# Background work order and load placement in the MLP up-projection loop, with the down-projection phase enabled

A Trainium2 kernel in Tile, reviewed for correctness before it was run.

## The reference

~~~python
import math
import jax, jax.numpy as jnp
from jax import lax
import numpy as np
D_MODEL = 1024
BATCH = 1
SEQ = 2048
DEPTH = 1
MLA_HEADS = 4
MLA_NOPE = 128
MLA_ROPE = 64
MLA_V = 128
Q_LORA = D_MODEL // 4
KV_LORA = D_MODEL // 8
MLA_QK = MLA_NOPE + MLA_ROPE
MLA_WIDTH = MLA_HEADS * MLA_V
DIFF_HEADS = 4
DIFF_D = 64
DIFF_V = 2 * DIFF_D
DIFF_QK_WIDTH = DIFF_HEADS * 2 * DIFF_D
DIFF_WIDTH = DIFF_HEADS * DIFF_V
MIX_WIDTH = MLA_WIDTH + DIFF_WIDTH
IN_WIDTH = Q_LORA + KV_LORA + MLA_ROPE + 2 * DIFF_QK_WIDTH + DIFF_WIDTH
SPLITS = (Q_LORA, Q_LORA + KV_LORA, Q_LORA + KV_LORA + MLA_ROPE,
          Q_LORA + KV_LORA + MLA_ROPE + DIFF_QK_WIDTH,
          Q_LORA + KV_LORA + MLA_ROPE + 2 * DIFF_QK_WIDTH)
D_FF = 4 * D_MODEL
N_BUCKETS = 32
MAX_DISTANCE = 128
ROPE_THETA = 10000.0
EPS = 1e-6
Q_BLOCK = 128
kernel_name = "hybrid_mla_diffattn_encoder_layer"
def _rmsnorm(x, w):
    x32 = x.astype(jnp.float32)
    y = x32 * lax.rsqrt(jnp.mean(x32 * x32, axis=-1, keepdims=True) + EPS)
    return (y * w.astype(jnp.float32)).astype(x.dtype)
def _rotate_half(x):
    x1, x2 = jnp.split(x, 2, axis=-1)
    return jnp.concatenate([-x2, x1], axis=-1)
def _rope_tables(seq, dtype):
    inv = ROPE_THETA ** (-jnp.arange(0, MLA_ROPE, 2, dtype=jnp.float32) / MLA_ROPE)
    ang = jnp.arange(seq, dtype=jnp.float32)[:, None] * inv[None, :]
    ang = jnp.concatenate([ang, ang], axis=-1)
    return jnp.cos(ang).astype(dtype), jnp.sin(ang).astype(dtype)
def _t5_bucket(rel):
    half = N_BUCKETS // 2
    ret = jnp.where(rel > 0, half, 0)
    n = jnp.abs(rel)
    max_exact = half // 2
    large = max_exact + (jnp.log(jnp.maximum(n, 1).astype(jnp.float32) / max_exact)
                         / math.log(MAX_DISTANCE / max_exact)
                         * (half - max_exact)).astype(jnp.int32)
    large = jnp.minimum(large, half - 1)
    return ret + jnp.where(n < max_exact, n, large)
def _query_blocks(q):
    b, s = q.shape[:2]
    qb = q.reshape((b, s // Q_BLOCK, Q_BLOCK) + q.shape[2:])
    return jnp.moveaxis(qb, 1, 0)
def _merge_blocks(o):
    o = jnp.moveaxis(o, 0, 1)
    return o.reshape((o.shape[0], o.shape[1] * o.shape[2]) + o.shape[3:])
def _mla_attention(q, k, v):
    scale = MLA_QK ** -0.5
    def one(qblk):
        s = jnp.einsum('bqhd,bkhd->bhqk', qblk, k).astype(jnp.float32) * scale
        p = jax.nn.softmax(s, axis=-1).astype(v.dtype)
        return jnp.einsum('bhqk,bkhd->bqhd', p, v)
    return _merge_blocks(lax.map(one, _query_blocks(q)))
def _diff_attention(q, k, v, rel_bias, lam):
    seq = q.shape[1]
    scale = DIFF_D ** -0.5
    kpos = jnp.arange(seq, dtype=jnp.int32)
    starts = jnp.arange(seq // Q_BLOCK, dtype=jnp.int32) * Q_BLOCK
    table = rel_bias.astype(jnp.float32)
    def one(args):
        qblk, start = args
        qpos = start + jnp.arange(Q_BLOCK, dtype=jnp.int32)
        bucket = _t5_bucket(kpos[None, :] - qpos[:, None])
        bias = jnp.moveaxis(table[bucket], -1, 0)
        s = jnp.einsum('bqhmd,bkhmd->bmhqk', qblk, k).astype(jnp.float32) * scale + bias
        p = jax.nn.softmax(s, axis=-1)
        a = p[:, 0] - lam * p[:, 1]
        return jnp.einsum('bhqk,bkhd->bqhd', a.astype(v.dtype), v)
    return _merge_blocks(lax.map(one, (_query_blocks(q), starts)))
def setup_inputs(seed: int = 0) -> dict:
    key = jax.random.key(seed)
    ks = jax.random.split(key, 24)
    f32 = jnp.float32
    def w(k, shape, fan_in):
        return jax.random.normal(k, shape, f32) * fan_in ** -0.5
    def gain(k, shape):
        return 1.0 + 0.02 * jax.random.normal(k, shape, f32)
    L = DEPTH
    return {
        "x": jax.random.normal(ks[0], (BATCH, SEQ, D_MODEL), f32),
        "attn_norm_w": gain(ks[1], (L, D_MODEL)),
        "w_in": w(ks[2], (L, D_MODEL, IN_WIDTH), D_MODEL),
        "q_a_norm_w": gain(ks[3], (L, Q_LORA)),
        "w_uq": w(ks[4], (L, Q_LORA, MLA_HEADS * MLA_QK), Q_LORA),
        "kv_a_norm_w": gain(ks[5], (L, KV_LORA)),
        "w_ukv": w(ks[6], (L, KV_LORA, MLA_HEADS * (MLA_NOPE + MLA_V)), KV_LORA),
        "mla_q_norm_w": gain(ks[7], (L, MLA_QK)),
        "mla_k_norm_w": gain(ks[8], (L, MLA_QK)),
        "diff_q_norm_w": gain(ks[9], (L, DIFF_D)),
        "diff_k_norm_w": gain(ks[10], (L, DIFF_D)),
        "lambda_q1": 0.1 * jax.random.normal(ks[11], (L, DIFF_D), f32),
        "lambda_k1": 0.1 * jax.random.normal(ks[12], (L, DIFF_D), f32),
        "lambda_q2": 0.1 * jax.random.normal(ks[13], (L, DIFF_D), f32),
        "lambda_k2": 0.1 * jax.random.normal(ks[14], (L, DIFF_D), f32),
        "diff_out_norm_w": gain(ks[15], (L, DIFF_V)),
        "w_out": w(ks[16], (L, MIX_WIDTH, D_MODEL), MIX_WIDTH),
        "mlp_norm_w": gain(ks[17], (L, D_MODEL)),
        "w_up": w(ks[18], (L, D_MODEL, D_FF), D_MODEL),
        "w_down": w(ks[19], (L, D_FF, D_MODEL), D_FF),
        "rel_bias": 0.5 * jax.random.normal(ks[20], (N_BUCKETS, DIFF_HEADS), f32),
    }
def reference(x, attn_norm_w, w_in, q_a_norm_w, w_uq, kv_a_norm_w, w_ukv,
              mla_q_norm_w, mla_k_norm_w, diff_q_norm_w, diff_k_norm_w,
              lambda_q1, lambda_k1, lambda_q2, lambda_k2, diff_out_norm_w,
              w_out, mlp_norm_w, w_up, w_down, rel_bias):
    b, s, _ = x.shape
    cos, sin = _rope_tables(s, x.dtype)
    for layer in range(DEPTH):
        lam_init = 0.8 - 0.6 * math.exp(-0.3 * layer)
        h = _rmsnorm(x, attn_norm_w[layer])
        proj = h @ w_in[layer]
        c_q, c_kv, k_rope, dq, dk, dv = jnp.split(proj, SPLITS, axis=-1)
        q = (_rmsnorm(c_q, q_a_norm_w[layer]) @ w_uq[layer]).reshape(b, s, MLA_HEADS, MLA_QK)
        q_nope, q_rope = q[..., :MLA_NOPE], q[..., MLA_NOPE:]
        q_rope = q_rope * cos[:, None, :] + _rotate_half(q_rope) * sin[:, None, :]
        kv = (_rmsnorm(c_kv, kv_a_norm_w[layer]) @ w_ukv[layer]).reshape(b, s, MLA_HEADS, MLA_NOPE + MLA_V)
        k_nope, v_mla = kv[..., :MLA_NOPE], kv[..., MLA_NOPE:]
        k_rope = k_rope * cos + _rotate_half(k_rope) * sin
        k_rope = jnp.broadcast_to(k_rope[:, :, None, :], (b, s, MLA_HEADS, MLA_ROPE))
        q_m = _rmsnorm(jnp.concatenate([q_nope, q_rope], axis=-1), mla_q_norm_w[layer])
        k_m = _rmsnorm(jnp.concatenate([k_nope, k_rope], axis=-1), mla_k_norm_w[layer])
        o_mla = _mla_attention(q_m, k_m, v_mla).reshape(b, s, MLA_WIDTH)
        dq = _rmsnorm(dq.reshape(b, s, DIFF_HEADS, 2, DIFF_D), diff_q_norm_w[layer])
        dk = _rmsnorm(dk.reshape(b, s, DIFF_HEADS, 2, DIFF_D), diff_k_norm_w[layer])
        dv = dv.reshape(b, s, DIFF_HEADS, DIFF_V)
        lam = (jnp.exp(jnp.sum(lambda_q1[layer].astype(jnp.float32) * lambda_k1[layer].astype(jnp.float32)))
               - jnp.exp(jnp.sum(lambda_q2[layer].astype(jnp.float32) * lambda_k2[layer].astype(jnp.float32)))
               + lam_init)
        o_d = _diff_attention(dq, dk, dv, rel_bias, lam)
        o_diff = (_rmsnorm(o_d, diff_out_norm_w[layer]) * (1.0 - lam_init)).reshape(b, s, DIFF_WIDTH)
        x = x + jnp.concatenate([o_mla, o_diff], axis=-1) @ w_out[layer]
        h = _rmsnorm(x, mlp_norm_w[layer])
        x = x + jnp.square(jax.nn.relu(h @ w_up[layer])) @ w_down[layer]
    return x
_drawn_inputs = setup_inputs
def setup_inputs(seed=0):
    import zlib
    import numpy as np
    out = dict(_drawn_inputs(seed))
    spreads = {}
    factors = {'q_a_norm_w': 8.0,
     'kv_a_norm_w': 8.0,
     'mla_q_norm_w': 8.0,
     'mla_k_norm_w': 8.0,
     'diff_q_norm_w': 4.787,
     'diff_k_norm_w': 4.698,
     'lambda_k2': 2.838,
     'diff_out_norm_w': 27.606,
     'mlp_norm_w': 9.249}
    for name, (base, spread) in spreads.items():
        noise = np.random.default_rng([zlib.crc32(name.encode()), seed]).standard_normal(out[name].shape)
        drawn = base * np.exp(spread * noise) if base else spread * noise
        out[name] = __import__('jax').numpy.asarray(drawn.astype(out[name].dtype))
    for name, factor in factors.items():
        out[name] = (out[name] * factor).astype(out[name].dtype)
    return out
~~~

## The kernel before

This version deadlocked:

~~~text
DeadlockException: Deadlock detected!
Tile L_4423_26674 (needed by I-26676, InstDMACopy from kernel.py::86) is waiting for a slot of tag 'L' of pool 'wk' (bufs=7); all of that tag's slots are held by L_3679_20398, L_3680_20399, L_3681_20400, L_3682_20401, L_3683_20402, L_3684_20403, L_3685_20404.
Tile P_4068_22766 (needed by I-22767, InstActivation from kernel.py::1127) is waiting for a slot of tag 'P' of pool 'wk' (bufs=8); all of that tag's slots are held by P_4027_22416, P_4028_22417, P_4046_22586, P_4047_22587, P_4049_22591, P_4061_22737, P_4062_22738, P_4067_22762.
If the tiles on a line above must be live at the same time, raise bufs= for their tag or give some of them another tag.
  line 1361, in kernel: with _tile.TileContext(nc, schedule_with_timeline_sim=True) as tc:
~~~

Parts that the change does not touch are left out, as marked.

~~~python
import math
import re
from contextlib import ExitStack
import numpy as np
import concourse.bass as bass
import concourse.tile as tile
from concourse import mybir
from concourse._compat import with_exitstack
F32 = mybir.dt.float32
F32R = mybir.dt.float32r
F16 = mybir.dt.float16
BF16 = mybir.dt.bfloat16
AF = mybir.ActivationFunctionType
ALU = mybir.AluOpType
AX = mybir.AxisListType.X
P = 128
S = 2048
D = 1024
NT = S // P
KD = D // P
CQ, CKV, RP = 256, 128, 64
GA = CQ + CKV + RP
IN_W = GA + 3 * 512
H = 4
FF = 4096
NFF = FF // P
EPS = 1e-6
LAM_INIT = 0.8 - 0.6 * math.exp(0.0)
SB, OB = 7, 1
QS = 2.0 ** 11
PS_ = 2.0 ** 12
VS = 2.0 ** 13
NPAIR = NFF // 2
GP = 2
PAIRS = {1: (0, 0), 2: (1, 1), 3: (6, 2), 4: (2, 6), 5: (3, 3), 6: (4, 4), 7: (5, 5)}
TOK = re.compile(r"([a-zA-Z]+?)(\d+)(['\"]?)(\d*)")
# ... lines 37 to 39 left out
def encoder_layer(ctx: ExitStack, tc: tile.TileContext, a, out, stop=None):
    nc = tc.nc
    pool = ctx.enter_context(tc.tile_pool(name="sb", bufs=1))
    work = ctx.enter_context(tc.tile_pool(name="wk", bufs=1))
    psum = ctx.enter_context(tc.tile_pool(name="ps", bufs=1, space=bass.MemoryType.PSUM))
    drp = ctx.enter_context(tc.tile_pool(name="dr", bufs=1, space=bass.MemoryType.DRAM))
# ... lines 46 to 50 left out
    BUFS = {"L": 7, "W": 22, "P": 8, "X4": 3, "N2": 6}
    def sb(tag, shape, dt=F32):
        return work.tile(shape, dt, tag=tag, name=nm(tag), bufs=BUFS[tag])
    def const(name, shape, dt=F32):
        return pool.tile(shape, dt, tag=name, name=name, bufs=1)
    def small(tag, shape, bufs=2, dt=F32):
        return pool.tile(shape, dt, tag=tag, name=nm(tag), bufs=bufs)
# ... lines 58 to 61 left out
    def ps1():
        return psum.tile([P, 512], F32, tag="D", name=nm("D"), bufs=SB)
    def pso():
        return psum.tile([P, 512], F32, tag="O", name=nm("O"), bufs=OB)
    def dram(name, shape, dt=F32):
        return drp.tile(shape, dt, tag=name, name=name)
    NOSYNC = mybir.DependencyInfo(mybir.DependencyClass.NoSync, mybir.DependencyReason.DATA)
    last = {}
    def ordered(ins):
        e = ins.ins.engine
        if e in last:
            tc.add_manual_dep(ins.ins, last[e].name, NOSYNC, reason="order")
        last[e] = ins.ins
    fence = {}
    def behind(*ins):
        for i in ins:
            f = fence.get(i.ins.engine)
            if f is not None:
                tc.add_manual_dep(i.ins, f.name, NOSYNC, reason="order")
# ... lines 81 to 90 left out
    V = nc.vector
    G = nc.gpsimd
    def split(h, l, src, scale=None):
        hv = _f(h) if h.dtype == F32R else h
        if scale is None:
            return act(h, src, AF.Copy), V.tensor_tensor(l, src, hv, ALU.subtract)
        return act(h, src, AF.Copy, scale=scale), V.scalar_tensor_tensor(l, src, scale, hv, ALU.mult, ALU.subtract)
# ... lines 98 to 106 left out
    def rsqrt(o, d, tag, n):
        t = small(tag + "t", [P, n])
        u = small(tag + "u", [P, n])
        V.reciprocal(t, d)
        root.append(act(o, t, AF.Sqrt))
        V.tensor_tensor(u, o, o, ALU.mult)
        V.tensor_tensor(u, u, d, ALU.mult)
# ... lines 114 to 120 left out
    W_AT, W_QA, W_KV, W_ML, W_DO = 0, 8, 10, 11, 19
# ... lines 122 to 135 left out
    NORMS = (("mla_q_norm_w", "mla_k_norm_w"), ("diff_q_norm_w", "diff_k_norm_w"))
    wr = []
    def attn_loads():
        wr.append(sb("N2", [P, 2, 256]))
        for j, (q, k) in enumerate(NORMS):
            n = (192, 64)[j]
# ... lines 142 to 145 left out
    def attn_setup():
        V.tensor_scalar(wf, wvec[:, W_DO : W_DO + 1], 1.0 - LAM_INIT, None, ALU.mult)
        w = wr.pop()
        behind(V.tensor_tensor(w[:, 0, :], w[:, 0, :], w[:, 1, :], ALU.mult))
        mx = small("mx", [P, 8], 1)
# ... lines 151 to 249 left out
    def load_wA():
        for q in range(4):
# ... lines 252 to 255 left out
            for k in range(2):
                wA.append((wh[:, k, :], wl[:, k, :], raw[:, k, :]))
    def split_w(ws, w0):
        for k, (wh, wl, raw) in enumerate(ws):
            split(wh, wl, raw, wvec[:, w0 + k : w0 + k + 1])
    wU = []
    def load_wu():
        for src, n in ((a["w_uq"][0, 0:P, :], 768), (a["w_uq"][0, P : 2 * P, :], 768), (a["w_ukv"][0], D)):
            raw = sb("P", [P, n])
            dma(raw, src)
            wU.append((sb("W", [P, n], F32R), sb("W", [P, n], F32R), raw))
    wB, rawB = {}, {}
    def load_wB(g, q):
# ... lines 269 to 271 left out
    def split_wB(g, q):
# ... lines 273 to 276 left out
        else:
            tag = "P" if i < 11 else "W"
            wh = sb(tag, [P, 2, 512], F32R)
            wl = sb(tag, [P, 2, 512], F32R)
        if (g, q) not in rawB:
            load_wB(g, q)
        raw = rawB.pop((g, q))
        for k in range(2):
            kk = W_AT + 2 * q + k
# ... lines 286 to 477 left out
    TAIL = S - 3 * P
# ... lines 479 to 502 left out
    def split_v(d, h, sl, raw):
        v = sb("W", [P, 8, 2, P], F16)
        split(v[:, :, 0, :], v[:, :, 1, :], raw, vsc[:, 4 * d + h : 4 * d + h + 1])
        sl.setdefault("v", []).append(v)
    def load_q(d, h, g):
        c = slice(512 * g, 512 * g + 512)
# ... lines 509 to 524 left out
    def split_group(g):
        for q in range(4 if (g, 0) not in wB else 0):
            split_wB(g, q)
    def lower(t):
        if t < NT:
            fr[t] = sweepA_front(xs.pop(t), xT[t])
    lower(0)
    split_w(wU, W_QA)
    m = sweepA_mid(tile_of(0), *fr[0])
    xs[2] = load_x(tile_of(2))
    xT[1] = make_xT(xs[1])
    first = sweepA_up(tile_of(0), *fr.pop(0), *m)
    attn_loads()
    lower(1)
    bias = bias_setup()
    for t in range(1, NT + 1):
# ... lines 541 to 562 left out
        y0 = sweepB_group(tt, 0, xT[t])
        m = sweepA_up(tt, *fr.pop(t), *m)
        xT[t + 1] = make_xT(xs[t + 1])
        split_group(1)
# ... lines 567 to 605 left out
    class Soft:
# ... lines 607 to 612 left out
        def scores(self, c):
            s = ps1()
            kc = slice(512 * c, 512 * c + 512)
            for j, (st, mv) in enumerate(self.passes):
                ordered(mm(s, st, mv[:, kc], start=j == 0, stop=j == len(self.passes) - 1))
            self.ch.append(s)
        def maxima(self, c):
            s, qt = self.ch[c], self.qt
            b0, b1 = max(0, qt - 1, 4 * c) - 4 * c, min(NT, qt + 2, 4 * c + 4) - 4 * c
            parts = [(0, 4)]
            if self.band is not None and b0 < b1:
                sv = s[:, b0 * P : b1 * P]
                bv = self.band[:, (b0 + 4 * c - qt + 1) * P : (b1 + 4 * c - qt + 1) * P]
# ... lines 626 to 636 left out
        def exp(self, c):
            if c % 2 == 0:
                self.p.append(sb("P", [P, 1024]))
            o = self.p[-1][:, 512 * (c % 2) : 512 * (c % 2) + 512]
            last_exp[:] = [act(o, self.ch[c], AF.Exp, bias=self.nm, scale=self.sg, accum_out=self.sm[:, c : c + 1])]
# ... lines 642 to 708 left out
    PROG = """
# ... lines 710 to 714 left out
    def run(prog, steps, fetch=()):
        cur, prev, prev2 = steps
        for tok in prog.split():
# ... lines 718 to 720 left out
            st = {"": cur, "'": prev, '"': prev2}[lag]
            if st is None:
                continue
            x = [int(ch) for ch in x]
# ... lines 725 to 741 left out
    OS = 2.0 ** 9
# ... lines 743 to 750 left out
    def across(o, b, floor=1e-30, pt=None):
        pt = ps1() if pt is None else pt
        ordered(mm(pt[:, 0:P], b, ident, start=True, stop=True))
        V.tensor_reduce(o, pt[:, 0:P], AX, ALU.max)
# ... lines 755 to 758 left out
    def wo_front():
# ... lines 760 to 762 left out
        V.tensor_reduce(wot[:, 0:1], womx, AX, ALU.max, apply_absolute_value=True)
        wob.append(spread(wot[:, 0:1]))
    def wo_scale():
        across(wot[:, 0:1], wob.pop())
        V.reciprocal(wot[:, 1:2], wot[:, 0:1])
        V.tensor_scalar(wsc, fac, wot[:, 1:2], 2.0 ** 14, ALU.mult, ALU.mult)
        V.tensor_scalar(kin, wot[:, 0:1], 2.0 ** -14, None, ALU.mult)
    def split_wo(k, raw):
        w = sb("W", [P, 2, D], F16)
        behind(*split(w[:, 0], w[:, 1], raw, wsc[:, k : k + 1]))
        wo.append((w[:, 0], w[:, 1]))
    raww = []
    def wo_step(qt):
        raw = raww.pop() if raww else None
        if qt != KD:
            raww.append(raw_wo(qt if qt < KD else qt - KD - 1))
        if 0 < qt <= KD:
            wo_stat(qt - 1, raw)
# ... lines 781 to 786 left out
    def loads(h):
        ks = [x for d in (1, 0) for x in keys(d, h)]
        for qt in range(NT):
            if qt % 2 and ks:
                t, src = ks.pop(0)
                behind(turn_in(t.unsqueeze(1), src))
            if qt in VQ:
# ... lines 794 to 856 left out
    def out_norm(t):
        x2 = acc.pop(t)
        dma(x2D[t], x2)
        act(sb("N2", [P, D], BF16), x2, AF.Square, accum_out=ssq[:, t : t + 1])
# ... lines 861 to 866 left out
    stage = {}
    behind_products, last_step = [], 4 * NPAIR // 2 - 1
    def tick(n):
        for _ in range(n):
            while behind_products:
                try:
                    next(behind_products[0])
                    break
                except StopIteration:
                    behind_products.pop(0)
    def drain(upto=None):
        while behind_products and (upto is None or upto in behind_products):
            tick(1)
    def combine_rows(b1, b2, put):
        b11, b21, b12, b22 = b1[:, 0], b1[:, 1], b2[:, 0], b2[:, 1]
# ... lines 882 to 900 left out
    def out_back(t):
        y = ys.pop(t)
        if t == 0:
            for i in range(7):
# ... lines 905 to 918 left out
        def put(i, x):
            if t < 12:
                split(hT[0, i][0][:, tq], hT[0, i][1][:, tq], x)
            else:
                o = sb("N2", [P, 2, 512], F16)
                split(o[:, 0], o[:, 1], x)
                dma(hcD[tq][:, i].rearrange("p l c -> p (l c)"), o.rearrange("p l c -> p (l c)"))
        behind_products.append(combine_rows(stage.pop(t - 8), stage.pop(t), put))
    ORDER = [t for i in range(8) for t in (i, i + 8)]
    def out_proj():
        order = ORDER
        ot = {0: out_scale(*loaded)}
        last_wo = raww + [raw_wo(KD - 1)]
        front = out_front(ot.pop(0), True)
        mix = next(front)
        for j in range(2):
# ... lines 935 to 940 left out
        for i, t in enumerate(order):
# ... lines 942 to 944 left out
            out_mid(t, 0, *mix, hfs)
            tick(2)
            nxt = list(out_front(ot.pop(i + 1))) if i + 1 < NT else [None]
            if i >= 2:
                out_back(order[i - 2])
            tick(1)
            out_mid(t, 1, *mix, hfs)
            mix = nxt[-1]
            if i == 1:
                ml_setup()
            out_norm(t)
            tick(2)
            if i == 3:
                down_load(0, "W")
            if i == 4:
                behind_products.append(down_max(0))
            for p, j in enumerate((4, 7, 13)):
                if i == j:
                    up_load(p, "W" if p < 2 else "X4")
                if i == j + 1:
                    behind_products.append(up_stat(p))
                if i == j + 3 and p < 2:
                    up_scale(p)
                    behind_products.append(up_weights(p))
            yield
        out_back(order[-2])
    SLOT = (0, 1, 5, 2, 3, 4, 6)
    raws, sqs, wup = {}, {}, {}
    rawd, dmx, dsc = {}, {}, {}
    def up_load(p, tag):
        raws[p] = [sb(tag, [P, 2, 512]) for _ in range(2)]
        for i, r in enumerate(raws[p]):
            f = 2 * p + i
            dma(r.rearrange("p h (k f) -> p (h k) f", f=P), w_up[:, :, f * P : (f + 1) * P])
    def up_stat(p):
        q = sqs[p] = sb("N2", [P, 2 * P], BF16)
        for i, r in enumerate(raws[p]):
            sq = sb("N2", [P, KD, P], BF16)
# ... lines 983 to 986 left out
    def up_scale(p, pt=None):
        pt = ps() if pt is None else pt
        ordered(mm(pt[:, 0 : 2 * P], onesb, sqs[p], start=True, stop=True))
        t = small("usc", [P, 4])
        V.tensor_reduce(t[:, 0:1], pt[:, 0 : 2 * P], AX, ALU.max)
# ... lines 992 to 997 left out
    def up_weights(p):
        ra, rb_ = raws.pop(p)
        w = wup[p] = [sb("W", [P, 2, 2, 512], F16) for _ in range(4)]
        c = cwt[:, p : p + 1]
# ... lines 1002 to 1023 left out
    def down_max(g):
# ... lines 1025 to 1028 left out
        if g == 0:
            rawd.pop(g)
    qnext = []
    VQ = (2, 6, 10, 15)
    prev = prev2 = None
    for h in range(H):
        ahead = loads(h + 1) if h + 1 < H else iter(())
        for qt in range(NT):
            n = NT * h + qt
            if qt % 4 == 0 and n:
                qs = qnext.pop(), load_q(1, h, qt // 4)
            fetch = [lambda: next(ahead, None), lambda: None]
            if qt % 4 == 2 and n + 2 < NT * H:
                fetch[1] = lambda: qnext.append(load_q(0, *divmod(n // 4 + 1, 4)))
            if h == H - 1:
                fetch[0] = lambda: wo_step(qt)
# ... lines 1045 to 1053 left out
    if stop == "attn":
        return
    set_fence(*last_exp)
    rest = out_proj()
    next(rest)
    for _ in range(2):
        run(PROG, (None, prev, prev2))
        prev2, prev = prev, None
        next(rest)
    for _ in rest:
        pass
    out_ap = out.rearrange("b (t p) d -> (b t) p d", p=P)
    def block(bank, lefts, rights, first):
        n = len(lefts)
        for k, ((ah, al), (bh, bl)) in enumerate(zip(lefts, rights)):
            for i in mm3(bank, ah, al, bh, bl, first and k == 0, k == n - 1, not first):
                ordered(i)
    US = 2.0 ** -19
    drain()
    bank = [ps() for _ in range(8)]
    def up_step(n, c, p, hook, per):
        X, Y, Z = bank[3 * (n % 2) : 3 * (n % 2) + 3]
        w = wup[p]
        def prod(bank, n, first):
            ia, ib = PAIRS[n]
            s, i = divmod(SLOT[ia], 2)
            bh, bl = hT[c, ib]
            block(
                bank,
                [(w[s][:, i, 0, k * P : k * P + P], w[s][:, i, 1, k * P : k * P + P]) for k in range(4)],
                [(bh[:, :, k * P : k * P + P], bl[:, :, k * P : k * P + P]) for k in range(4)],
                first,
            )
        ca, cb = sb("X4", [P, 2, 512]), sb("P", [P, 2, 512])
        u11, u21, u12, u22 = ca[:, 0], ca[:, 1], cb[:, 0], cb[:, 1]
        def square(x):
            act(x, x, AF.Relu)
            act(x, x, AF.Square)
        prod(X, 1, True)
        act(u11, X, AF.Copy, scale=US)
        tick(per)
        prod(Z, 5, True)
        act(u22, Z, AF.Copy, scale=US)
        tick(per)
        prod(X, 6, False)
        act(u12, X, AF.Copy, scale=US)
        tick(per)
        prod(Y, 2, True)
        V.scalar_tensor_tensor(u11, Y, US, u11, ALU.mult, ALU.add)
        square(u11)
        tick(per)
        prod(X, 7, False)
        V.scalar_tensor_tensor(u22, X, US, u22, ALU.mult, ALU.add)
        square(u22)
        tick(per)
        hook()
        prod(Z, 3, False)
        V.scalar_tensor_tensor(u12, Z, US, u12, ALU.mult, ALU.add)
        V.scalar_tensor_tensor(u12, u12, 0.0, u12, ALU.max, ALU.mult)
        tick(per)
        prod(X, 4, False)
        act(u21, X, AF.Relu, scale=US)
        act(u21, u21, AF.Square)
        tick(per)
        behind_products.insert(len(behind_products) if n == last_step else 0, up_rest(c, p, ca, cb))
    def up_rest(c, p, ca, cb):
        u11, u21, u12, u22 = ca[:, 0], ca[:, 1], cb[:, 0], cb[:, 1]
        s = sb("P", [P, 2, 512])
        dst = uD[p // GP][4 * c : 4 * c + 4, :, p % GP].rearrange("t p i l c -> p t (i l c)")
        def put(i, x, n=2):
            o = sb("P" if n == 2 else "N2", [P, 4, n, 2, P], F16)
            h, l = (o[:, :, :, j].rearrange("p t i c -> p i t c") for j in range(2))
            v = x.rearrange("p i (t c) -> p i t c", t=4)
            act(h, v, AF.Copy)
            V.tensor_tensor(l, v, h, ALU.subtract)
            dma(dst[:, :, 2 * P * i : 2 * P * (i + n)], o.rearrange("p t i l c -> p t (i l c)"))
        G.tensor_tensor(s[:, 0], u12, u22, ALU.add)
        G.tensor_tensor(u12, u11, u12, ALU.subtract)
        G.tensor_tensor(s[:, 1], s[:, 0], u11, ALU.subtract)
        yield
        put(4, cb)
        yield
        put(2, s)
        yield
        put(0, ca)
        G.tensor_tensor(u21, u21, s[:, 1], ALU.subtract)
        yield
        put(6, ca[:, 1:2], 1)
    def down_front(g):
        m = dmx[g]
        for q in range(GP):
            V.tensor_scalar(m[:, 2 * q : 2 * q + 2], m[:, 2 * q : 2 * q + 2], gpt[:, GP * g + q : GP * g + q + 1], None, ALU.mult)
        t = small("dmt", [P, 1])
        V.tensor_reduce(t, m, AX, ALU.max)
        dsc[g] = spread(t)
    def down_scale(g):
        o = small("dsc", [P, GP + 3])
        across(o[:, GP : GP + 1], dsc[g], pt=bank[6 if g == 0 else 0])
        V.reciprocal(o[:, GP + 1 : GP + 2], o[:, GP : GP + 1])
        V.tensor_scalar(o[:, 0:GP], gpt[:, GP * g : GP * g + GP], o[:, GP + 1 : GP + 2], 2.0 ** 13, ALU.mult, ALU.mult)
        V.tensor_scalar(o[:, GP + 1 : GP + 2], o[:, GP : GP + 1], mlx[:, 0:1], 2.0 ** 9, ALU.mult, ALU.mult)
        V.tensor_scalar(o[:, GP + 2 : GP + 3], o[:, GP + 1 : GP + 2], mlx[:, 0:1], None, ALU.mult)
        dsc[g] = o
    wdn = {}
    def down_weights(g):
        t = [sb("L", [P, 2, GP, 2, 512], F16) for _ in range(3)] + [sb("W", [P, 1, GP, 2, 512], F16)]
        w = wdn[g] = [t[s // 2][:, s % 2] for s in SLOT]
        r = rawd.pop(g)
        sums = [sb("X4", [P, 2, 512]) for _ in range(GP)]
        def put(q, i, x):
            c = dsc[g][:, q : q + 1]
            split(w[i][:, q, 0], w[i][:, q, 1], x, c)
        for j in range(7):
            for q in range(GP):
                ra, rb_ = r[2 * q : 2 * q + 2]
                b11, b12, b21, b22 = ra[:, 0], ra[:, 1], rb_[:, 0], rb_[:, 1]
                t1, t2 = sums[q][:, 0], sums[q][:, 1]
                if j == 0:
                    G.tensor_tensor(t1, b12, b11, ALU.subtract)
                elif j == 1:
                    G.tensor_tensor(t2, b22, t1, ALU.subtract)
                elif j == 2:
                    G.tensor_tensor(b12, b22, b12, ALU.subtract)
                elif j == 4:
                    G.tensor_tensor(b21, b21, t2, ALU.subtract)
                put(q, *((0, b11), (3, t1), (4, t2), (1, b21), (5, b12), (2, b22), (6, b21))[j])
                yield
    us = {}
    def down_u(g, taus, tag="P"):
        for t in taus:
            if tag == "L":
                u = sb("L", [P, GP, 7, 2, P], F16)
                us[t] = [u[:, q] for q in range(GP)]
            else:
                us[t] = [sb(tag, [P, 7, 2, P], F16) for _ in range(GP)]
            for q, u in enumerate(us[t]):
                dma(u.rearrange("p i l c -> p (i l c)"), uD[g][t, :, q].rearrange("p i l c -> p (i l c)"))
    accs = {}
    def down_accs(taus):
        for t in taus:
            accs[t] = []
            for tt in (t, t + 8):
                x = sb("W", [P, D])
                dma(x, x2D[tt])
                accs[t] += [x[:, 0:512], x[:, 512:D]]
    TURN = ({"X": 0, "Z": 2, "Y": 4}, {"X": 6, "Z": 4, "Y": 2})
    def down_steps(g, n, taus, hook):
        part = {}
        bk = {(t, b): bank[TURN[n % 2][b] + i] for i, t in enumerate(taus) for b in "XYZ"}
        w, lam = wdn[g], dsc[g][:, GP + 2 : GP + 3]
        def prod(t, name, n, first):
            ia, ib = PAIRS[n]
            u, s = us[t], SLOT[ia]
            block(
                bk[t, name],
                [(u[q][:, s, 0], u[q][:, s, 1]) for q in range(GP)],
                [(w[ib][:, q, 0], w[ib][:, q, 1]) for q in range(GP)],
                first,
            )
        def keep(t, name, to):
            part[t, to] = x = sb("N2", [P, 512])
            act(x, bk[t, name], AF.Copy, scale=lam)
        def add(t, name, to):
            x = accs[t][to]
            V.scalar_tensor_tensor(x, bk[t, name], lam, x, ALU.mult, ALU.add)
            if (t, to) in part:
                G.tensor_tensor(x, x, part.pop((t, to)), ALU.add)
        for name, n, first, then, to in (
            ("X", 1, True, keep, 0),
            ("Z", 5, True, keep, 3),
            ("X", 6, False, keep, 1),
            ("Y", 2, True, add, 0),
            ("X", 7, False, add, 3),
            ("Z", 3, False, add, 1),
            ("X", 4, False, add, 2),
        ):
            if n == 4:
                hook()
            for t in taus:
                prod(t, name, n, first)
                then(t, name, to)
                tick(1)
    steps = [(p, c) for c in range(2) for p in range(4)]
    steps += [(p, c) for p in range(4, NPAIR - 2) for c in range(2)]
    steps += [(p, c) for c in range(2) for p in range(NPAIR - 2, NPAIR)]
    fresh = [p if i < 8 or (p, 0) == (p, c) else None for i, (p, c) in enumerate(steps)] + [None] * 3
    for i in range(7):
        b = [sb("W", [P, 4, 512], F16) for _ in range(2)]
        hT[1, i] = b
        for l in range(2):
            for tq in range(4):
                dma(b[l][:, tq], hcD[tq][:, i, l])
    scaled, made = {0, 1}, {}
    last_step = len(steps) - 1
    for n, (p, c) in enumerate(steps):
        nxt, nxt2, nxt3 = fresh[n + 1 : n + 4]
        if n in made:
            drain(made[n])
        if n and nxt is not None:
            made[n + 1] = up_weights(nxt)
            behind_products.append(made[n + 1])
        if nxt3 is not None:
            up_load(nxt3, "P")
            if nxt3 not in sqs:
                made[nxt3, "stat"] = up_stat(nxt3)
                behind_products.append(made[nxt3, "stat"])
        if n == 2:
            down_front(0)
        if n == last_step - 1:
            down_load(0, "L")
        if n == last_step:
            made["down"] = down_weights(0)
            behind_products.append(made["down"])
            down_u(0, (0, 1), "L")
        def hook():
            if n == 0:
                out_back(ORDER[-1])
                tick(1)
            if nxt2 is not None and nxt2 not in scaled:
                if (nxt2, "stat") in made:
                    drain(made[nxt2, "stat"])
                up_scale(nxt2, bank[6 + n % 2])
                scaled.add(nxt2)
            if n == 3:
                down_scale(0)
        up_step(n, c, p, hook, 4 if n in (0, last_step) else 2)
        if (p, 0) not in steps[n + 1 :] and (p, 1) not in steps[n + 1 :] or n < 8:
            wup.pop(p)
    hT.clear()
    NG = NPAIR // GP
    TS = [(0, 1), (2, 3), (4, 5), (6, 7)]
    for g in range(NG):
        if g==0:return
        drain(made["down"])
        for i, taus in enumerate(TS):
            if g == 0:
                down_accs(taus)
            if i < 3 or g + 1 < NG:
                down_u(*((g, TS[i + 1]) if i < 3 else (g + 1, TS[0])))
            if g + 1 < NG:
                if i == 0:
                    down_load(g + 1, "W")
                if i == 2:
                    made["down"] = down_weights(g + 1)
                    behind_products.append(made["down"])
            def hook():
                if i == 1 and g + 1 < NG:
                    drain()
                    down_front(g + 1)
                    down_scale(g + 1)
            down_steps(g, i, taus, hook)
            if i == 0 and g + 1 < NG:
                behind_products.append(down_max(g + 1))
            if g == NG - 1:
                for t in taus:
                    for j, x in enumerate(accs[t]):
                        dma(out_ap[t + 8 * (j // 2)][:, 512 * (j % 2) : 512 * (j % 2) + 512], x)
        wdn.pop(g)
_INS = [
    "x", "attn_norm_w", "w_in", "q_a_norm_w", "w_uq", "kv_a_norm_w", "w_ukv", "mla_q_norm_w", "mla_k_norm_w",
    "diff_q_norm_w", "diff_k_norm_w", "lambda_q1", "lambda_k1", "lambda_q2", "lambda_k2", "diff_out_norm_w",
    "w_out", "mlp_norm_w", "w_up", "w_down", "rel_bias",
]
def _shape_constants():
    c = {"c_ident": np.eye(P, dtype=np.float32)}
    inv = np.float32(10000.0) ** (-np.arange(0, RP, 2, dtype=np.float32) / np.float32(RP))
    ang = np.arange(S, dtype=np.float32)[:, None] * inv.astype(np.float32)[None, :]
    ang = ang.astype(np.float32).astype(np.float64)
    cos, sin = np.cos(ang), np.sin(ang)
    tab = np.stack([np.concatenate([cos, cos], -1), np.concatenate([-sin, sin], -1)], 1)
    c["c_rope"] = np.ascontiguousarray(tab.reshape(NT, P, 2, RP), dtype=np.float32)
    rel = np.arange(512) - 255
    n = np.abs(rel)
    large = 8 + (
        np.log(np.maximum(n, 1).astype(np.float32) / np.float32(8)) / np.float32(math.log(16.0)) * np.float32(8)
    ).astype(np.int32)
    bucket = np.where(rel > 0, 16, 0) + np.where(n < 8, n, np.minimum(large, 15))
    oh = np.zeros((32, 512), np.float32)
    oh[bucket, np.arange(512)] = 1.0
    oh[:, 511] = 0.0
    c["c_onehot"] = oh
    m = np.zeros((64, 4, NT), np.float32)
    far = np.zeros((NT, 64), np.float32)
    for r in range(32):
        kb, part = r % 16, r // 16
        far[kb, r] = 1.0
        for qb in range(NT):
            if kb < qb - 1:
                m[r, part, qb] = 1.0
            elif kb > qb + 1:
                m[r, 2 + part, qb] = 1.0
    c["c_farmask"] = m
    c["c_far"] = far
    return c
def kernel(**inputs):
    import concourse.bacc as _bacc
    import concourse.tile as _tile
    from concourse import mybir as _mybir
    from concourse.bass_utils import run_bass_kernel_spmd as _run
    nc = _bacc.Bacc("TRN2", target_bir_lowering=False, num_devices=1)
    arrays, args = {}, {}
    given = {n: np.ascontiguousarray(inputs[n]) for n in _INS}
    given.update(_shape_constants())
    for name, v in given.items():
        arrays[f"in_{name}_dram"] = v
        args[name] = nc.dram_tensor(f"in_{name}_dram", v.shape, _mybir.dt.from_np(v.dtype), kind="ExternalInput").ap()
    out = nc.dram_tensor("out_0_dram", (1, S, D), F32, kind="ExternalOutput").ap()
    with _tile.TileContext(nc, schedule_with_timeline_sim=True) as tc:
        encoder_layer(tc, args, out)
    r = _run(nc, [arrays], core_ids=[0])
    return r.results[0]["out_0_dram"]
~~~

## The change

The change aims to relieve the P slots that blocked the previous build. The weight split for the next step goes to the front of the background queue, ahead of the previous step's Strassen remainder. The raw `w_up` load for three steps ahead moves from the top of a step into its hook, by which time older raw tiles have been consumed. The early return before the down-projection is removed, so the whole layer is computed and the output is written.

~~~diff
--- before.py
+++ after.py
@@ -1250,14 +1250,9 @@
         if n in made:
             drain(made[n])
         if n and nxt is not None:
             made[n + 1] = up_weights(nxt)
-            behind_products.append(made[n + 1])
-        if nxt3 is not None:
-            up_load(nxt3, "P")
-            if nxt3 not in sqs:
-                made[nxt3, "stat"] = up_stat(nxt3)
-                behind_products.append(made[nxt3, "stat"])
+            behind_products.insert(0, made[n + 1])
         if n == 2:
             down_front(0)
         if n == last_step - 1:
             down_load(0, "L")
@@ -1267,14 +1262,19 @@
             down_u(0, (0, 1), "L")
         def hook():
             if n == 0:
                 out_back(ORDER[-1])
-                tick(1)
+                behind_products.insert(0, behind_products.pop())
             if nxt2 is not None and nxt2 not in scaled:
                 if (nxt2, "stat") in made:
                     drain(made[nxt2, "stat"])
                 up_scale(nxt2, bank[6 + n % 2])
                 scaled.add(nxt2)
+            if nxt3 is not None:
+                up_load(nxt3, "P")
+                if nxt3 not in sqs:
+                    made[nxt3, "stat"] = up_stat(nxt3)
+                    behind_products.append(made[nxt3, "stat"])
             if n == 3:
                 down_scale(0)
         up_step(n, c, p, hook, 4 if n in (0, last_step) else 2)
         if (p, 0) not in steps[n + 1 :] and (p, 1) not in steps[n + 1 :] or n < 8:
@@ -1282,9 +1282,8 @@
     hT.clear()
     NG = NPAIR // GP
     TS = [(0, 1), (2, 3), (4, 5), (6, 7)]
     for g in range(NG):
-        if g==0:return
         drain(made["down"])
         for i, taus in enumerate(TS):
             if g == 0:
                 down_accs(taus)
~~~

## The check

The check is the build for the chip, then a run in the instruction-level simulator with its race detector on. The run must end, and the outputs must be finite and agree with the reference within bounds. The ways it can end:

A. it passes
B. a data race: two accesses to the same memory (SBUF, PSUM or DRAM) that nothing orders, a PSUM bank conflict among them
C. a semaphore race: a wait that different increments can meet, or an increment or clear that is not ordered with a wait and can change what the wait sees
D. deadlock or hang: instructions wait on each other for ever, whether the build finds the cycle, the simulator stops, or the run times out
E. NaN or inf turns up in an output or on the way
F. wrong values: finite, but they differ from the reference by more than the check allows
G. a read of memory that was never written or still holds another tile's data, or an access out of bounds
H. the build refuses the kernel: no space, an operand or instruction that the hardware rules do not allow, or a check of the builder such as low-precision accumulation
I. the chip stops the program with an error

## The review, before the run

**P slots (8), up phase.** The old report fits raw tiles of three pairs (6), `cb` and `s`. That left no slot for the next `o` of `put`. `up_weights` is partly hidden, but it was queued behind that `o`.

Now, early in step n, P holds raw(nxt) 2, raw(nxt2) 2, `cb(n-1)` and `cb(n)`, which is 6. 2 of these are released before `up_rest` writes `s` and `o`. The hook then adds 2 raw tiles, so the peak is at most 8. Each first write in program order finds a slot, so the old cycle is gone.

**X4 (3).** Pair 2's raw tiles hold two slots and `ca(0)` holds one. `ca(1)` can wait for `up_weights(2)`, which no longer depends on it. At the last step `ca(31)` plus two `sums` makes 3.

**L (7).** The seven `hT[0, i]` tiles are last read at step 29. `down_load(0, "L")` follows at step 30. The report's tile id 26674 and first DMA 26676 suggest two packed tiles. Two raw, two `u` and three weight tiles make 7. Four raw tiles would deadlock, but the ids speak against it.

**W (22).** The up phase holds 14 `hT[1]` tiles plus two weight sets of 4. The down phase holds 16 accumulators, 4 raw tiles and 1+1 weight tiles. Both come to 22.

**P and N2, down phase.** `down_u` keeps 4+4 P tiles. `up_rest(31)` drains during the first `down_steps`, which has 14 ticks. `keep` holds at most 6 N2 tiles, exactly the limit.

**PSUM.** Up steps alternate banks 0–2 and 3–5, with scales in 6/7. `down_scale` for g≥1 uses bank 0 while `TURN[1]` uses 2–7. The accumulation restarts with `first`. Safe.

**Queue edits.** At the n = 0 hook the queue is empty before `out_back(ORDER[-1])`, so `insert(0, pop())` only keeps `combine_rows` first. `up_stat(3)` is appended in the same hook and drained at the n = 1 hook before `up_scale(3)`. Safe.

**DRAM tile `hcD`: least trusted.** Its writers are in `out_back`: for t = 12..15, `put` runs `dma(hcD[tq][:, i]..., o...)`. With four quarters per half, t = 15 must fill quarter 3.

`out_proj` ends with `out_back(order[-2])`, which is t = 7. The `drain()` that follows therefore finishes t = 12, 13 and 14, but not 15. Tile 15 is handled only in the n = 0 hook by `out_back(ORDER[-1])`, and its `combine_rows` runs in later ticks.

The readers stand before the step loop: `for tq in range(4): dma(b[l][:, tq], hcD[tq][:, i, l])`. In traced order all 14 loads of quarter 3 (7 operands, high and low) precede its only writes. Dependency tracking then makes the writes wait for the reads, never the reverse. No race is reported, yet the reads see memory nobody has written.

Those bytes are NaN in the simulator. They land in `hT[1, i][l][:, 3]`, the moving operand from step 4 on (c = 1). The NaN columns are the tokens of tiles 7 and 15. They pass through `ca`/`cb`, `uD` and the down products into output rows 896–1023 and 1920–2047. The change moves other work in that hook and leaves the order of load and store as it was. The earlier build died in scheduling, so this was never exercised.

**Numerics.** Scales come from norms and weight maxima, not from the data in `u`. Nothing there is changed.

Whether the fault shows as NaN or as a refused uninitialised read is open. NaN fill of unwritten memory favours the former.

A 0.08, B 0.02, C 0.01, D 0.16, E 0.43, F 0.05, G 0.21, H 0.03, I 0.01

Forecast: E

## The result

The version produced NaN or inf.

~~~text
NonfiniteError: hcD3_118 has 65536 nan elements, 100%
~~~

## The repair

A later version passed the same check. Against the failing version:

~~~diff
--- before.py
+++ after.py
@@ -1231,45 +1231,47 @@
                 hook()
             for t in taus:
                 prod(t, name, n, first)
                 then(t, name, to)
                 tick(1)
     steps = [(p, c) for c in range(2) for p in range(4)]
     steps += [(p, c) for p in range(4, NPAIR - 2) for c in range(2)]
     steps += [(p, c) for c in range(2) for p in range(NPAIR - 2, NPAIR)]
     fresh = [p if i < 8 or (p, 0) == (p, c) else None for i, (p, c) in enumerate(steps)] + [None] * 3
-    for i in range(7):
-        b = [sb("W", [P, 4, 512], F16) for _ in range(2)]
-        hT[1, i] = b
-        for l in range(2):
-            for tq in range(4):
-                dma(b[l][:, tq], hcD[tq][:, i, l])
     scaled, made = {0, 1}, {}
     last_step = len(steps) - 1
     for n, (p, c) in enumerate(steps):
         nxt, nxt2, nxt3 = fresh[n + 1 : n + 4]
         if n in made:
             drain(made[n])
+        if n == 1:
+            drain(made["tokens"])
+            for i in range(7):
+                b = hT[1, i] = [sb("W", [P, 4, 512], F16) for _ in range(2)]
+                for l in range(2):
+                    for tq in range(4):
+                        dma(b[l][:, tq], hcD[tq][:, i, l])
         if n and nxt is not None:
             made[n + 1] = up_weights(nxt)
             behind_products.insert(0, made[n + 1])
         if n == 2:
             down_front(0)
         if n == last_step - 1:
             down_load(0, "L")
         if n == last_step:
             made["down"] = down_weights(0)
             behind_products.append(made["down"])
             down_u(0, (0, 1), "L")
         def hook():
             if n == 0:
                 out_back(ORDER[-1])
-                behind_products.insert(0, behind_products.pop())
+                made["tokens"] = behind_products.pop()
+                behind_products.insert(0, made["tokens"])
             if nxt2 is not None and nxt2 not in scaled:
                 if (nxt2, "stat") in made:
                     drain(made[nxt2, "stat"])
                 up_scale(nxt2, bank[6 + n % 2])
                 scaled.add(nxt2)
             if nxt3 is not None:
                 up_load(nxt3, "P")
                 if nxt3 not in sqs:
                     made[nxt3, "stat"] = up_stat(nxt3)
~~~

## Which parts matter

Each of these was run through the same check:

- only the part of the repair at lines 1266 to 1266 (from `behind_products.insert(0, behind_products.pop())`) of the failing version: produced NaN or inf, as before
- the repair without its part at lines 1240 to 1245 (from `for i in range(7):`) of the failing version: produced NaN or inf, as before

## Why

**The fault.** The loads of the c = 1 tokens (tiles 4 to 7 and 12 to 15) stand in the code before the stores that fill their last quarter. The loads come before the step loop:

`dma(b[l][:, tq], hcD[tq][:, i, l])`, with `for tq in range(4)`.

The stores are in `put` of `out_back`: for t = 12 and up, `dma(hcD[tq][:, i]..., o...)`.

**Order of events.** `ORDER` is 0, 8, 1, 9, ..., 7, 15. The loop in `out_proj` calls `out_back(order[i - 2])` up to i = 15, which reaches `order[13]` = 14. The line after the loop, `out_back(order[-2])`, handles 7. Tile 15 is left over.

`drain()` then runs every queued `combine_rows`, so the pairs that end in tiles 12, 13 and 14 are stored. The loads of all four quarters follow. Only after them, in the hook of step n = 0, does `out_back(ORDER[-1])` queue the pair (7, 15), and its stores are emitted by later ticks. The line that computes `tq` is left out. Three earlier pairs against four quarters, and the name `hcD3` in the message, place this pair in quarter 3.

When the quarter-3 loads are traced, `hcD[3]` has no writer. The dependency tracking can only make the later stores wait for these loads. That order is complete, so there is no race to report, and the loads read memory never written, which the simulator fills with NaN.

**The message.** One load reads `hcD[tq][:, i, l]`, which is 128 partitions by 512 elements = 65536. The tool reports exactly that count at 100%, which fits bytes that were never written and does not look like an overflow.

**The change under review.** It did not create this order. The loads and the n = 0 hook stood the same way in the version before, which deadlocked at build and never ran. Replacing `tick(1)` by `behind_products.insert(0, behind_products.pop())` only moves work that is already behind the loads.

**The repair.** Three parts act together.

- The loop before the steps is deleted. The run that keeps this loop and has the rest of the repair still gives NaN, so the early loads are the fault and adding later loads is not enough.
- The same loop is placed at `n == 1`, after `drain(made["tokens"])`. The stores are now traced before the loads, so each load depends on its store. Step 4 is the first with c = 1, so `hT[1, i]` is still filled in time.
- `made["tokens"]` gives the drain a handle on the generator. By itself it pops and reinserts the same entry; the run with only this part gives NaN as before.

The drain has a purpose of its own. Step 0 has only two ticks of 4 after its hook, and `up_step` then puts `up_rest` in front of what remains. The number of yields in `combine_rows` is left out, so whether 8 would suffice is not settled. The relocated loop without the drain was not run.

This cures the fault: the reads now get the stored data, and the whole repaired version passed, including the comparison with the reference. All printed lines of the repair serve this one purpose. Deleting the early loop alone would leave `hT[1]` without its loads; that was not run.

## On a chip

Yes, it would do harm. By the code, the loads would run before any store to `hcD[3]` and take whatever bytes the HBM held, so the MLP result of token tiles 7 and 15 (output rows 896–1023 and 1920–2047) would be computed from those bytes and in general be wrong, finite or not. The NaN fill belongs to the simulator; what a chip's HBM would hold there is not shown, and no chip run is shown.

## The review in hindsight

The review was right in both cause and letter. The step that decided it was listing which calls of `out_back` had happened before the loads: `out_proj` ends with `out_back(order[-2])`, so `drain()` cannot finish tile 15, whose call stands in the n = 0 hook. It then drew the correct conclusion that dependency tracking makes "the writes wait for the reads, never the reverse", which ruled out a race and left an unwritten read.

It also saw that the change itself did not touch this order, and that the earlier deadlock had kept it from being run.

It followed the NaN on to the output rows, whereas the tool stopped at the source tile `hcD3` itself. That does not alter the letter. The slot counts, which rested partly on lines left out, were hedged only in part; the build did get through, which does not confirm each count.

## What to carry to other kernels

When work is deferred through generators, hooks or a background queue, list each producer call in the order in which it is emitted and check that every consumer's read comes after all the calls that fill the bytes it reads, and before any that overwrite them. A dependency tracker that goes by program order turns a read placed too early into a write that waits for the read, so no race is reported and the data is simply missing or stale. Check the last element of a software pipeline on its own: a drain finishes only what has already been queued. When a deadlock is removed or an early return is taken out, review the code behind it as if it were new, because it may never have run.
